# Relaxing stage-boundary waits: u stores, SSM output and state stores, the last shared-expert store, and the last table level

A Trainium2 kernel in raw Bass, reviewed for correctness before it was run.

## The reference

~~~python
import math
import jax, jax.numpy as jnp
from jax import lax
import numpy as np
D_MODEL = 1024
BATCH = 1
SEQ = 1024
DEPTH = 1
DEC_BATCH = 1
DEC_SEQ = 64
PAST_LEN = 512
CHUNK = 64
D_MIX = D_MODEL
D_SSM = D_MIX // 2
D_CONV = D_MIX - D_SSM
SSM_GROUP = 16
N_SSM_GROUPS = D_SSM // SSM_GROUP
SSM_STATE = 64
CONV_WIDTH = 3
CONV_HEADS = 8
D_PROJ = D_SSM + 3 * D_CONV
N_EXPERTS = 64
TOP_K = 6
N_EXPERT_GROUPS = 8
TOPK_GROUPS = 4
D_EXPERT = 256
D_SHARED = D_EXPERT
ROUTED_SCALE = 2.5
MOE_BLOCK = 128
DEEPNORM_ALPHA = (2.0 * DEPTH) ** 0.25
DEEPNORM_BETA = (8.0 * DEPTH) ** -0.25
LN_EPS = 1e-5
RMS_EPS = 1e-6
kernel_name = 'hybrid_s5_shortconv_moe_stream'
def layer_norm(x, g, b):
    xf = x.astype(jnp.float32)
    mu = xf.mean(-1, keepdims=True)
    var = jnp.square(xf - mu).mean(-1, keepdims=True)
    return ((xf - mu) * lax.rsqrt(var + LN_EPS) * g.astype(jnp.float32) + b.astype(jnp.float32)).astype(x.dtype)
def rms_norm(x, g):
    xf = x.astype(jnp.float32)
    return (xf * lax.rsqrt(jnp.mean(xf * xf, -1, keepdims=True) + RMS_EPS) * g.astype(jnp.float32)).astype(x.dtype)
def _complex_affine_combine(e1, e2):
    a1r, a1i, b1r, b1i = e1
    a2r, a2i, b2r, b2i = e2
    return (a2r * a1r - a2i * a1i,
            a2r * a1i + a2i * a1r,
            a2r * b1r - a2i * b1i + b2r,
            a2r * b1i + a2i * b1r + b2i)
def s5_ssm(u, h0_re, h0_im, lam_re, lam_im, log_dt, b_re, b_im, c_re, c_im, d_skip):
    bsz, l, _ = u.shape
    uf = u.astype(jnp.float32).reshape(bsz, l, N_SSM_GROUPS, SSM_GROUP)
    lr = lam_re.astype(jnp.float32)
    li = lam_im.astype(jnp.float32)
    dt = jnp.exp(log_dt.astype(jnp.float32))[:, None]
    mag = jnp.exp(lr * dt)
    ar = mag * jnp.cos(li * dt)
    ai = mag * jnp.sin(li * dt)
    den = lr * lr + li * li
    qr = ((ar - 1.0) * lr + ai * li) / den
    qi = (ai * lr - (ar - 1.0) * li) / den
    br_ = b_re.astype(jnp.float32)
    bi_ = b_im.astype(jnp.float32)
    bbar_r = qr[..., None] * br_ - qi[..., None] * bi_
    bbar_i = qr[..., None] * bi_ + qi[..., None] * br_
    bu_r = jnp.einsum('blgc,gpc->blgp', uf, bbar_r)
    bu_i = jnp.einsum('blgc,gpc->blgp', uf, bbar_i)
    h0r = h0_re.astype(jnp.float32)
    h0i = h0_im.astype(jnp.float32)
    bu_r = bu_r.at[:, 0].add(ar * h0r - ai * h0i)
    bu_i = bu_i.at[:, 0].add(ar * h0i + ai * h0r)
    a_r = jnp.broadcast_to(ar, bu_r.shape)
    a_i = jnp.broadcast_to(ai, bu_i.shape)
    _, _, hr, hi = lax.associative_scan(_complex_affine_combine, (a_r, a_i, bu_r, bu_i), axis=1)
    y = (jnp.einsum('blgp,gcp->blgc', hr, c_re.astype(jnp.float32))
         - jnp.einsum('blgp,gcp->blgc', hi, c_im.astype(jnp.float32))
         + d_skip.astype(jnp.float32).reshape(N_SSM_GROUPS, SSM_GROUP) * uf)
    return y.reshape(bsz, l, D_SSM), hr[:, -1], hi[:, -1]
def gated_short_conv(gate_b, gate_c, v, buf, conv_w):
    cv = gate_c * v
    full = jnp.concatenate([buf.astype(cv.dtype), cv], axis=1)
    l = v.shape[1]
    y = full[:, 0:l] * conv_w[0]
    for k in range(1, CONV_WIDTH):
        y = y + full[:, k:k + l] * conv_w[k]
    return gate_b * y, full[:, full.shape[1] - (CONV_WIDTH - 1):]
def token_mixing(h, h0_re, h0_im, conv_buf, w_in, lam_re, lam_im, log_dt, ssm_b_re, ssm_b_im,
                 ssm_c_re, ssm_c_im, ssm_d, w_glu, b_glu, conv_w, beta_ssm, beta_conv, w_out):
    p = h @ w_in
    u, gb, gc, v = jnp.split(p, [D_SSM, D_SSM + D_CONV, D_SSM + 2 * D_CONV], axis=-1)
    y_ssm, hT_re, hT_im = s5_ssm(u, h0_re, h0_im, lam_re, lam_im, log_dt, ssm_b_re, ssm_b_im,
                                 ssm_c_re, ssm_c_im, ssm_d)
    g = jax.nn.gelu(y_ssm)
    y_ssm = (g * jax.nn.sigmoid(g @ w_glu.astype(jnp.float32) + b_glu.astype(jnp.float32))).astype(h.dtype)
    y_conv, new_buf = gated_short_conv(gb, gc, v, conv_buf, conv_w)
    mixed = jnp.concatenate([rms_norm(y_ssm, beta_ssm), rms_norm(y_conv, beta_conv)], axis=-1)
    return mixed @ w_out, hT_re, hT_im, new_buf
def route(h, w_router, router_bias):
    t = h.shape[0]
    scores = jax.nn.sigmoid((h @ w_router).astype(jnp.float32))
    sel = scores + router_bias.astype(jnp.float32)
    per_group = N_EXPERTS // N_EXPERT_GROUPS
    grp_score = lax.top_k(sel.reshape(t, N_EXPERT_GROUPS, per_group), 2)[0].sum(-1)
    _, top_g = lax.top_k(grp_score, TOPK_GROUPS)
    gmask = jnp.any(top_g[..., None] == jnp.arange(N_EXPERT_GROUPS), axis=-2)
    masked = jnp.where(jnp.repeat(gmask, per_group, axis=-1), sel, -jnp.inf)
    _, top_e = lax.top_k(masked, TOP_K)
    w = jnp.take_along_axis(scores, top_e, axis=-1)
    w = w / jnp.sum(w, -1, keepdims=True) * ROUTED_SCALE
    return top_e, w
def routed_experts(h, top_e, top_w, w_gate, w_up, w_down):
    t, d = h.shape
    tk = t * TOP_K
    n_blocks = tk // MOE_BLOCK + N_EXPERTS
    rows = n_blocks * MOE_BLOCK
    flat_e = top_e.reshape(-1)
    flat_tok = jnp.repeat(jnp.arange(t, dtype=jnp.int32), TOP_K)
    flat_w = top_w.reshape(-1)
    order = jnp.argsort(flat_e)
    e_sorted = flat_e[order]
    counts = jnp.bincount(flat_e, length=N_EXPERTS)
    padded = (counts + MOE_BLOCK - 1) // MOE_BLOCK * MOE_BLOCK
    pad_end = jnp.cumsum(padded)
    pad_start = pad_end - padded
    start = jnp.cumsum(counts) - counts
    dest = pad_start[e_sorted] + jnp.arange(tk) - start[e_sorted]
    row_tok = jnp.full((rows,), t, jnp.int32).at[dest].set(flat_tok[order])
    row_w = jnp.zeros((rows,), flat_w.dtype).at[dest].set(flat_w[order])
    block_e = jnp.minimum(jnp.searchsorted(pad_end, jnp.arange(n_blocks) * MOE_BLOCK, side='right'),
                          N_EXPERTS - 1)
    h_pad = jnp.concatenate([h, jnp.zeros((1, d), h.dtype)], axis=0)
    def expert_block(args):
        tok, e = args
        xb = h_pad[tok]
        hid = jax.nn.silu(xb @ w_gate[e]) * (xb @ w_up[e])
        return hid @ w_down[e]
    yb = lax.map(expert_block, (row_tok.reshape(n_blocks, MOE_BLOCK), block_e))
    yb = yb.reshape(rows, d) * row_w[:, None].astype(yb.dtype)
    return jax.ops.segment_sum(yb, row_tok, num_segments=t + 1)[:t]
def moe_ffn(h, w_router, router_bias, w_gate, w_up, w_down, ws_gate, ws_up, ws_down):
    top_e, top_w = route(h, w_router, router_bias)
    routed = routed_experts(h, top_e, top_w, w_gate, w_up, w_down)
    shared = (jax.nn.silu(h @ ws_gate) * (h @ ws_up)) @ ws_down
    return routed.astype(h.dtype) + shared
def setup_inputs(seed: int = 0) -> dict:
    key = jax.random.key(seed)
    ks = list(jax.random.split(key, 40))
    nrm = lambda k, s: jax.random.normal(k, s, jnp.float32)
    L, G, P, E = DEPTH, N_SSM_GROUPS, SSM_STATE, N_EXPERTS
    inp = {}
    inp['x_prompt'] = nrm(ks[0], (BATCH, SEQ, D_MODEL))
    inp['x_sample'] = nrm(ks[1], (DEC_BATCH, DEC_SEQ, D_MODEL))
    inp['state_ssm_re'] = 0.3 * nrm(ks[2], (L, DEC_BATCH, G, P))
    inp['state_ssm_im'] = 0.3 * nrm(ks[3], (L, DEC_BATCH, G, P))
    inp['cache_conv'] = nrm(ks[4], (L, DEC_BATCH, CONV_WIDTH - 1, D_CONV))
    inp['ln_in_g'] = 1.0 + 0.02 * nrm(ks[5], (D_MODEL,))
    inp['ln_in_b'] = 0.02 * nrm(ks[6], (D_MODEL,))
    inp['w_in'] = nrm(ks[7], (L, D_MODEL, D_PROJ)) * D_MODEL ** -0.5
    inp['lam_re'] = -0.5 + 0.01 * nrm(ks[8], (L, G, P))
    inp['lam_im'] = jnp.pi * jnp.arange(P, dtype=jnp.float32) + 1e-3 * nrm(ks[9], (L, G, P))
    inp['log_dt'] = jax.random.uniform(ks[10], (L, G), jnp.float32, math.log(1e-3), math.log(1e-1))
    inp['ssm_b_re'] = nrm(ks[11], (L, G, P, SSM_GROUP)) * (2 * SSM_GROUP) ** -0.5
    inp['ssm_b_im'] = nrm(ks[12], (L, G, P, SSM_GROUP)) * (2 * SSM_GROUP) ** -0.5
    inp['ssm_c_re'] = nrm(ks[13], (L, G, SSM_GROUP, P)) * P ** -0.5
    inp['ssm_c_im'] = nrm(ks[14], (L, G, SSM_GROUP, P)) * P ** -0.5
    inp['ssm_d'] = nrm(ks[15], (L, D_SSM))
    inp['w_glu'] = nrm(ks[16], (L, D_SSM, D_SSM)) * D_SSM ** -0.5
    inp['b_glu'] = 0.02 * nrm(ks[17], (L, D_SSM))
    inp['conv_w'] = nrm(ks[18], (L, CONV_WIDTH, D_CONV)) * CONV_WIDTH ** -0.5
    inp['beta_ssm'] = 1.0 + 0.02 * nrm(ks[19], (L, D_SSM))
    inp['beta_conv'] = 1.0 + 0.02 * nrm(ks[20], (L, D_CONV))
    inp['w_out'] = nrm(ks[21], (L, D_MIX, D_MODEL)) * D_MIX ** -0.5 * DEEPNORM_BETA
    inp['ln1_g'] = 1.0 + 0.02 * nrm(ks[22], (L, D_MODEL))
    inp['ln1_b'] = 0.02 * nrm(ks[23], (L, D_MODEL))
    inp['w_router'] = nrm(ks[24], (L, D_MODEL, E)) * D_MODEL ** -0.5
    inp['router_bias'] = 0.01 * nrm(ks[25], (L, E))
    inp['w_gate'] = nrm(ks[26], (L, E, D_MODEL, D_EXPERT)) * D_MODEL ** -0.5
    inp['w_up'] = nrm(ks[27], (L, E, D_MODEL, D_EXPERT)) * D_MODEL ** -0.5
    inp['w_down'] = nrm(ks[28], (L, E, D_EXPERT, D_MODEL)) * D_EXPERT ** -0.5 * DEEPNORM_BETA
    inp['ws_gate'] = nrm(ks[29], (L, D_MODEL, D_SHARED)) * D_MODEL ** -0.5
    inp['ws_up'] = nrm(ks[30], (L, D_MODEL, D_SHARED)) * D_MODEL ** -0.5
    inp['ws_down'] = nrm(ks[31], (L, D_SHARED, D_MODEL)) * D_SHARED ** -0.5 * DEEPNORM_BETA
    inp['ln2_g'] = 1.0 + 0.02 * nrm(ks[32], (L, D_MODEL))
    inp['ln2_b'] = 0.02 * nrm(ks[33], (L, D_MODEL))
    return inp
def reference(x_prompt, x_sample, state_ssm_re, state_ssm_im, cache_conv, ln_in_g, ln_in_b,
              w_in, lam_re, lam_im, log_dt, ssm_b_re, ssm_b_im, ssm_c_re, ssm_c_im, ssm_d,
              w_glu, b_glu, conv_w, beta_ssm, beta_conv, w_out, ln1_g, ln1_b,
              w_router, router_bias, w_gate, w_up, w_down, ws_gate, ws_up, ws_down,
              ln2_g, ln2_b):
    hp = layer_norm(x_prompt, ln_in_g, ln_in_b)
    hs = layer_norm(x_sample, ln_in_g, ln_in_b)
    bp = hp.shape[0]
    n_prompt = hp.shape[0] * hp.shape[1]
    p_re, p_im, p_conv, s_re, s_im, s_conv = [], [], [], [], [], []
    for i in range(DEPTH):
        mix_w = (w_in[i], lam_re[i], lam_im[i], log_dt[i], ssm_b_re[i], ssm_b_im[i],
                 ssm_c_re[i], ssm_c_im[i], ssm_d[i], w_glu[i], b_glu[i], conv_w[i],
                 beta_ssm[i], beta_conv[i], w_out[i])
        zero_h = jnp.zeros((bp, N_SSM_GROUPS, SSM_STATE), jnp.float32)
        zero_buf = jnp.zeros((bp, CONV_WIDTH - 1, D_CONV), hp.dtype)
        mp, pr, pi, pc = token_mixing(hp, zero_h, zero_h, zero_buf, *mix_w)
        ms, sr, si, sc = token_mixing(hs, state_ssm_re[i], state_ssm_im[i], cache_conv[i], *mix_w)
        hp = layer_norm(DEEPNORM_ALPHA * hp + mp, ln1_g[i], ln1_b[i])
        hs = layer_norm(DEEPNORM_ALPHA * hs + ms, ln1_g[i], ln1_b[i])
        tokens = jnp.concatenate([hp.reshape(-1, D_MODEL), hs.reshape(-1, D_MODEL)], axis=0)
        f = moe_ffn(tokens, w_router[i], router_bias[i], w_gate[i], w_up[i], w_down[i],
                    ws_gate[i], ws_up[i], ws_down[i])
        hp = layer_norm(DEEPNORM_ALPHA * hp + f[:n_prompt].reshape(hp.shape), ln2_g[i], ln2_b[i])
        hs = layer_norm(DEEPNORM_ALPHA * hs + f[n_prompt:].reshape(hs.shape), ln2_g[i], ln2_b[i])
        p_re.append(pr); p_im.append(pi); p_conv.append(pc)
        s_re.append(sr); s_im.append(si); s_conv.append(sc)
    return (hp, hs, jnp.stack(p_re), jnp.stack(p_im), jnp.stack(p_conv),
            jnp.stack(s_re), jnp.stack(s_im), jnp.stack(s_conv))
_drawn_inputs = setup_inputs
def setup_inputs(seed=0):
    import zlib
    import numpy as np
    out = dict(_drawn_inputs(seed))
    spreads = {}
    factors = {'lam_re': 46.144, 'b_glu': 3.296, 'ln2_g': 20.464, 'ln2_b': 21.249}
    for name, (base, spread) in spreads.items():
        noise = np.random.default_rng([zlib.crc32(name.encode()), seed]).standard_normal(out[name].shape)
        drawn = base * np.exp(spread * noise) if base else spread * noise
        out[name] = __import__('jax').numpy.asarray(drawn.astype(out[name].dtype))
    for name, factor in factors.items():
        out[name] = (out[name] * factor).astype(out[name].dtype)
    return out
~~~

## The kernel before

This version passed the check below.

Parts that the change does not touch are left out, as marked.

~~~python
from contextlib import ExitStack
import numpy as np
import concourse.bass as bass
from concourse import mybir
ALU = mybir.AluOpType
ACT = mybir.ActivationFunctionType
F32 = mybir.dt.float32
F32R = mybir.dt.float32r
I32 = mybir.dt.int32
BF16 = mybir.dt.bfloat16
P = 128
D = 1024
KD = D // P
N_PROMPT = 1024
N_SAMPLE = 64
N_TOK = N_PROMPT + N_SAMPLE
N_TILES = (N_TOK + P - 1) // P
LAST_ROWS = N_TOK - (N_TILES - 1) * P
ROWS = N_TILES * P
D_HALF = 512
KH = D_HALF // P
GROUPS = 32
GC = 16
STATE = 64
GT = P // GC
T = 8
NK = N_TOK // T
NKP = N_PROMPT // T
N_EXP = 64
N_EGRP = 8
TOP_GROUPS = 4
TOP_K = 6
D_EXP = 256
ROUTED_SCALE = 2.5
IN_RING = 2
SPLIT_RING = 3
UP_SLOTS = 4
FIRST = 2
DN_SLOTS = 3
BEFORE = 6
SLOT_SETS = N_TILES + 1
SLOT_ROWS = N_EXP * SLOT_SETS * P
NO_SLOT = 131072
BIG, TAKEN = 3e38, -2e38
CW = 384
TOK_CHUNKS = [(0, CW), (CW, CW), (2 * CW, N_TOK - 2 * CW)]
ALPHA = 2.0 ** 0.25
LN_EPS = 1e-5
RMS_EPS = 1e-6
TWO_PI_HI = 6.28125
TWO_PI_MID = 0.0019350051879882812
TWO_PI_LO = 3.019915981956753e-07
ROUND = 12582912.0
PI_BELOW = 3.1415925
TRIPLES = [(0, 3), (3, 3), (6, 2)]
U_FIRST = 4
U_WIDE = 3
COLUMN = {"u": 0, "gb": KH, "gc": 2 * KH, "v": 3 * KH}
MIX_ORDER = [("v", 0), ("T", 0), ("gc", 0), ("v", 1), ("S", 0), ("gb", 0), ("Y", 0),
# ... lines 60 to 62 left out
TAB_LEVELS = 7
IN_TILES = [("u", c) for c in range(U_FIRST)] + [o for o in MIX_ORDER if o[0] in COLUMN]
class Names:
    pass
def chain(eng, own):
# ... lines 68 to 72 left out
    return link
def down_slot(e):
    return DN_SLOTS - 1 - e % DN_SLOTS
def bc(ap, axis, n):
# ... lines 77 to 79 left out
class Pools:
# ... lines 81 to 83 left out
    def sb(self, name, shape, dt=F32, side=None):
        return self.ctx.enter_context(self.nc.sbuf_tensor(f"{self.stage}_{name}", shape, dt, side=side))
    def ps(self, name, shape, dt=F32):
        return self.ctx.enter_context(self.nc.psum_tensor(f"{self.stage}_{name}", shape, dt))
    def sem(self, name):
        self.sems.append(self.nc.alloc_semaphore(f"{self.stage}_{name}"))
# ... lines 90 to 94 left out
def trunk_stage(nc, io, keep, co):
    with ExitStack() as ctx:
# ... lines 97 to 110 left out
        TURNS = 8
# ... lines 112 to 143 left out
        def _(sp):
# ... lines 145 to 174 left out
            for i in range(N_TILES):
                sp.wait_ge(s_h, i + 1)
                sp.dma_start(io.resid[i * P:(i + 1) * P, :], x[:, i, :]).then_inc(s_kept, 16)
                if i == 3:
                    weight(4)
            for c in range(U_FIRST):
                sp.wait_ge(s_uact, last_part[c] + 1)
                sp.dma_start(io.ud[c * P:(c + 1) * P, :], ut[:, c % U_WIDE, :]).then_inc(co.s_uout[c], 16)
                if c == U_WIDE - 1:
                    weight(5)
            sp.wait_ge(s_kept, 16 * N_TILES)
            sp.wait_ge(s_filled, 16)
            for c in range(U_FIRST):
                sp.wait_ge(co.s_uout[c], 16)
        @block.scalar
        def _(act):
            h0 = (io.state_ssm_re[0, 0], io.state_ssm_im[0, 0])
            lr = (io.lam_re[0],) * 2
            li = (io.lam_im[0],) * 2
            for k, (src, order) in enumerate((
                    (lr, (0, 1)), (li, (0, 1)), (h0, (0, 1)), (h0, (1, 0)))):
                slot = (0, 1, 3, 4)[k]
                for dst, s in dup(rows[:, slot, :], src, order):
# ... lines 198 to 212 left out
            def turned(i):
                for half in range(2):
                    n = 2 * i + half
                    act.wait_ge(s_tr, n + 1)
                    w = P if i < N_TILES - 1 else LAST_ROWS
                    act.activation(co.hT_h[:, 4 * half:4 * half + 4, i * P:i * P + w],
                                   pst[:, n % 3, :, 0:w], ACT.Copy).then_inc(s_ev, 1)
# ... lines 220 to 224 left out
            def u_out(n):
# ... lines 226 to 229 left out
                if c >= U_WIDE and ch == 0:
                    act.wait_ge(co.s_uout[c - U_WIDE], 16)
                act.activation(dst[:, lo // T:(lo + ln) // T, :],
                               pu[:, n % 3, 0:ln].rearrange("p (k s) -> p k s", s=T), ACT.Copy).then_inc(s_uact, 1)
# ... lines 234 to 489 left out
def mixing_stage(nc, io, keep, co):
    with ExitStack() as ctx:
# ... lines 492 to 495 left out
        SAMPLE = N_PROMPT + 2
        cacheT = m.sb("cacheT", [P, KH, 2])
        taps = m.sb("taps", [P, KH, 3])
        u = m.sb("u", [P, GT, NK])
        bt = m.sb("bt", [P, GT, P])
        btsw = m.sb("btsw", [P, GT, P])
        bp = m.sb("bp", [P, GT, P])
        c1 = m.sb("c1", [P, GT, (T + 1) * GC])
        c2 = m.sb("c2", [P, GT, T * GC])
        toep = m.sb("toep", [P, GT, P])
        kf = m.sb("kf", [GC, GT, 2 * T, GC])
        dd = m.sb("dd", [GC, GROUPS, GC])
        t1, t2 = m.sb("t1", [P, GT * (T + 1) * GC]), m.sb("t2", [P, GT * (T + 1) * GC])
        cos, sin, dec = (m.sb(n, [P, GT, NK]) for n in ("cos", "sin", "dec"))
        q1, q2 = keep.small[:, 0:GT * NKP // 2], keep.small[:, GT * NKP // 2:GT * NKP]
        w, g = (x[:, 0:GT * NK].rearrange("p (g k) -> p g k", g=GT) for x in (t1, t2))
        hc, hs = m.sb("hc", [P, GT, NK]), m.sb("hs", [P, GT, NK])
        y = m.sb("y", [P, GT, NK])
        fin = m.sb("fin", [P, 2, 2, GROUPS])
        swap = m.sb("swap", [P, P])
        fo = keep.small[0:GROUPS, 0:2 * P].rearrange("p (a b) -> p a b", a=2)
        proj = m.ps("proj", [P, 3, 512])
        sb = m.ps("ssm", [P, 4, 512])
        misc = m.ps("misc", [P, 512])
        s_small, s_const = m.sem("small"), m.sem("const")
        s_proj, s_pact, s_pdve = m.sem("proj"), m.sem("pact"), m.sem("pdve")
        s_uin, s_yout, s_ycout = m.sem("uin"), m.sem("yout"), m.sem("ycout")
        s_bp, s_bpt, s_bt, s_c, s_k, s_kev, s_kdma, s_toep = (
            m.sem(n) for n in ("bp", "bpt", "bt", "c", "k", "kev", "kdma", "toep"))
        s_tab, s_bu, s_app, s_hch, s_y, s_yev = (m.sem(n) for n in ("tab", "bu", "app", "hch", "y", "yev"))
        s_rot, s_cv, s_conv = m.sem("rot"), m.sem("cv"), m.sem("conv")
        s_cvout, s_fin, s_finp, s_finc, s_out = m.sem("cvout"), m.sem("fin"), m.sem("finp"), m.sem("finc"), m.sem("out")
        s_v, s_g = m.sem("vch"), m.sem("gch")
        block = ctx.enter_context(nc.Block())
        order, column = MIX_ORDER, COLUMN
        tiles = IN_TILES[U_FIRST:]
        emptied, act_n, dve_n = [], 0, 0
        for kind, _ in tiles:
            for _ in TOK_CHUNKS:
                if kind == "gc":
                    dve_n += 1
                    emptied.append((s_pdve, dve_n))
                else:
                    act_n += 1
                    emptied.append((s_pact, act_n))
        first = {o: 3 * i for i, o in enumerate(tiles)}
        pact_after = {o: emptied[first[o] + 2][1] for o in tiles}
        @block.sync
        def _(sp):
            def weight(i):
                kind, c = IN_TILES[i]
                sp.wait_ge(co.s_wl, i - IN_RING + 1)
                col = (column[kind] + c) * P
                sp.dma_start(co.win[:, i % IN_RING, :, :],
                             io.w_in[0].rearrange("(k p) n -> p k n", p=P)[:, :, col:col + P]).then_inc(
                                 co.s_w[i % IN_RING], 16)
            sent = [U_FIRST + 2]
            def weights(n):
                while sent[0] < min(n, len(IN_TILES)):
# ... lines 555 to 561 left out
            sp.dma_start(dd[:, :, :], io.ssm_d[0].rearrange("(g c) -> g c", c=GC).partition_broadcast(GC)).then_inc(s_small, 16)
            done = U_FIRST
            for kind, c in order:
                if kind in column:
                    done += 1
                if kind == "gb":
                    sp.wait_ge(s_conv, c + 1)
                    sp.dma_start(io.yc[c * P:(c + 1) * P, :], gb[:, :]).then_inc(s_ycout, 16)
                if kind == "T":
                    if c:
                        sp.wait_ge(s_y, 3 * c)
                    ud = io.ud[c * P:(c + 1) * P, :].rearrange("(g c) (s k) -> s c g k", g=GT, s=T)
                    for s in range(T):
                        sp.dma_start(u[GC * s:GC * (s + 1), :, :], ud[s]).then_inc(s_uin, 16)
                if kind == "S":
                    sp.wait_ge(s_kdma, c + 1)
                    for s in range(T):
                        sp.dma_start(toep[GC * s:GC * (s + 1), :, :].rearrange("p g (t c) -> p g t c", c=GC),
                                     kf[:, :, T - s:2 * T - s, :]).then_inc(s_toep, 16)
                if kind == "Y":
                    sp.wait_ge(s_yev, 3 * (c + 1))
                    yd = io.yd[c * P:(c + 1) * P, :].rearrange("(g c) (t k) -> t c g k", g=GT, t=T)
                    for s in range(T):
                        sp.dma_start(yd[s], y[GC * s:GC * (s + 1), :, :]).then_inc(s_yout, 16)
                weights(done + 3)
            n_out = 0
            sp.wait_ge(s_finc, 2)
            for k, (re, im) in enumerate(((io.out_ssm_re_p, io.out_ssm_im_p), (io.out_ssm_re_s, io.out_ssm_im_s))):
                sp.dma_start(re[0, 0], fo[:, k, 0:STATE]).then_inc(s_out, 16)
                sp.dma_start(im[0, 0], fo[:, k, STATE:P]).then_inc(s_out, 16)
                n_out += 2
            sp.wait_ge(s_out, 16 * n_out)
            sp.wait_ge(s_cvout, 16 * 4 * KH)
            sp.wait_ge(s_yout, 16 * T * KH)
            sp.wait_ge(s_ycout, 16 * KH)
        @block.scalar
        def _(act):
            def high(i):
                act.wait_ge(co.s_w[i % IN_RING], 16 * (i // IN_RING + 1))
                if i - SPLIT_RING >= U_FIRST:
                    act.wait_ge(s_proj, 3 * (i - SPLIT_RING - U_FIRST + 1))
                act.activation(co.win_h[:, i % SPLIT_RING, :, :], co.win[:, i % IN_RING, :, :], ACT.Copy).then_inc(co.s_wh, 1)
            high(U_FIRST + 1)
            for kind, c in order:
                if kind in column and IN_TILES.index((kind, c)) + 2 < len(IN_TILES):
                    high(IN_TILES.index((kind, c)) + 2)
                if kind in ("v", "gb"):
                    for (lo, ln) in TOK_CHUNKS:
# ... lines 610 to 612 left out
                        if kind == "v":
                            dst = v_sb[:, lo:lo + ln]
                            if c and lo == 0:
                                act.wait_ge(s_cv, c)
                        else:
                            dst = gb[:, lo:lo + ln]
                            if c and lo == 0:
# ... lines 620 to 628 left out
                        act.activation(btsw[:, 4 * h:4 * h + 4, 0:64], src[:, :, 64:128], ACT.Copy).then_inc(s_bt, 1)
                        act.activation(btsw[:, 4 * h:4 * h + 4, 64:128], src[:, :, 0:64], ACT.Copy).then_inc(s_bt, 1)
                if kind == "Y":
                    if c:
                        act.wait_ge(s_yout, 16 * T * c)
                    for j, (g0, gn) in enumerate(TRIPLES):
                        act.wait_ge(s_y, 3 * c + j + 1)
                        act.activation(y[:, g0:g0 + gn, :], sb[:, j, 0:gn * NK].rearrange("p (g k) -> p g k", g=gn),
                                       ACT.Copy).then_inc(s_yev, 1)
        @block.gpsimd
        def _(pool):
            link = chain(pool, s_g)
            link(pool.memset(cv[:, 0:2], 0.0))
            link(pool.memset(hc[:, :, 0:1], 0.0))
            link(pool.memset(hs[:, :, 0:1], 0.0))
            link(pool.memset(hs[:, :, NKP:NKP + 1], 0.0))
            link(pool.memset(swap[:, :], 0.0))
            link(pool.affine_select(out=swap[:, :], in_=swap[:, :], compare_op=ALU.not_equal, fill=-1.0,
                                    base=-64, pattern=[[-1, P]], channel_multiplier=1))
# ... lines 648 to 653 left out
            def new_cache(c):
                pool.wait_ge(s_cv, c + 1)
                with nc.allow_non_contiguous_dma(reason="a few columns"):
                    for dst, col in ((io.out_conv_p, N_PROMPT), (io.out_conv_s, N_TOK + 2)):
                        for k in range(2):
                            pool.dma_start(dst[0, 0, k, c * P:(c + 1) * P].rearrange("(p a) -> p a", a=1),
                                           cv[:, col + k:col + k + 1]).then_inc(s_cvout, 16)
            for c in range(KH):
                gs = slice(GT * c, GT * (c + 1))
                if c:
                    new_cache(c - 1)
# ... lines 665 to 677 left out
                link(pool.tensor_copy(cos[:, :, NKP:NK], cos[:, :, 0:NK - NKP]))
                pool.tensor_copy(sin[:, :, NKP:NK], sin[:, :, 0:NK - NKP]).then_inc(s_tab, 1)
                pool.wait_ge(s_tab, c + 1)
            new_cache(KH - 1)
        @block.tensor
        def _(pe):
            pn = 0
            for kind, c in order:
# ... lines 686 to 697 left out
                if kind == "T":
                    pe.wait_ge(s_bp, c + 1)
                    if c:
                        pe.wait_ge(s_yev, 3 * c)
                    for h in range(2):
                        for q in range(4):
# ... lines 704 to 728 left out
                if kind == "Y":
                    pe.wait_ge(s_toep, 16 * T * (c + 1))
                    pe.wait_ge(s_rot, c + 1)
                    for j, (g0, gn) in enumerate(TRIPLES):
# ... lines 733 to 737 left out
                        mm.then_inc(s_y, 1)
            pe.wait_ge(s_fin, KH)
            for k in range(2):
                pe.matmul(misc[0:GROUPS, k * P:(k + 1) * P], fin[:, k, 0, :], keep.ident[:, :], start=True, stop=False)
                mm = pe.matmul(misc[0:GROUPS, k * P:(k + 1) * P], fin[:, k, 1, :], swap[:, :], start=False, stop=True)
            mm.then_inc(s_finp, 1)
        @block.vector
        def _(v):
# ... lines 746 to 774 left out
            def lags(c):
                gs = slice(GT * c, GT * (c + 1))
                v.wait_ge(s_k, c + 1)
                v.wait_ge(s_const, 1)
                if c:
                    v.wait_ge(s_toep, 16 * T * c)
                for h in range(2):
                    cp = v.tensor_copy(kf[:, 4 * h:4 * h + 4, T:2 * T, :],
                                       sb[0:GC, 2 + h, :].rearrange("p (g s c) -> p g s c", g=4, s=T))
                cp.then_inc(s_kev, 1)
                v.wait_ge(s_kev, c + 1)
                tt(kf[:, :, T, :], kf[:, :, T, :], dd[:, gs, :], ALU.add).then_inc(s_kdma, 1)
            def last_level(c):
                gs = slice(GT * c, GT * (c + 1))
                n = 1 << TAB_LEVELS - 1
                er, ei = (bc(x[:, gs, TAB_LEVELS - 1], 2, n) for x in (co.er, co.eis))
                a, b = (x[:, 0:GT * n].rearrange("p (g k) -> p g k", g=GT) for x in (t1, t2))
                tt(a, cos[:, :, 0:n], er, ALU.mult)
                link(tt(b, sin[:, :, 0:n], ei, ALU.mult))
                link(tt(cos[:, :, n:2 * n], a, b, ALU.subtract))
                tt(a, sin[:, :, 0:n], er, ALU.mult)
                link(tt(b, cos[:, :, 0:n], ei, ALU.mult))
                link(tt(sin[:, :, n:2 * n], a, b, ALU.add))
            def scan(c):
                gs = slice(GT * c, GT * (c + 1))
                v.wait_ge(s_tab, c + 1)
                last_level(c)
                for j, (g0, gn) in enumerate(TRIPLES):
                    a, b = (0, 1) if j % 2 == 0 else (2, 3)
                    v.wait_ge(s_bu, 3 * c + j + 1)
                    x1 = t1[:, g0 * NK:(g0 + gn) * NK].rearrange("p (g k) -> p g k", g=gn)
                    x2 = t2[:, g0 * NK:(g0 + gn) * NK].rearrange("p (g k) -> p g k", g=gn)
                    pa = sb[:, a, 0:gn * NK].rearrange("p (g k) -> p g k", g=gn)
                    pb = sb[:, b, 0:gn * NK].rearrange("p (g k) -> p g k", g=gn)
                    tt(x1, pa, cos[:, g0:g0 + gn, :], ALU.mult)
                    link(tt(x2, pb, sin[:, g0:g0 + gn, :], ALU.mult), s_hch)
                flat = [x[:, 0:GT * NK].rearrange("p (g k) -> p g k", g=GT) for x in (t1, t2)]
                link(tt(w[:, :, :], flat[0], flat[1], ALU.add))
                link(tt(w[:, :, NKP], w[:, :, NKP], co.ah0[:, gs], ALU.add))
# ... lines 814 to 818 left out
                for dst, tab in ((hc, cos), (hs, sin)):
                    tt(dst[:, :, 1:NKP], g[:, :, 0:NKP - 1], tab[:, :, 0:NKP - 1], ALU.mult)
                    tt(dst[:, :, NKP + 1:NK], g[:, :, NKP:NK - 1], tab[:, :, NKP:NK - 1], ALU.mult)
                for k, last in enumerate((NKP - 1, NK - 1)):
                    tt(fin[:, k, 0, gs], g[:, :, last], cos[:, :, last], ALU.mult)
                    f = tt(fin[:, k, 1, gs], g[:, :, last], sin[:, :, last], ALU.mult)
                link(f, s_app)
                link(v.tensor_copy(hc[:, :, NKP], co.h0[:, gs]), s_rot)
                for k in range(2):
                    f = ts(fin[:, k, 1, gs], fin[:, k, 1, gs], co.sign[:, 0:1], None, ALU.mult)
                link(f, s_fin)
            def gate(c):
                for j, (lo, ln) in enumerate(TOK_CHUNKS):
                    i = first[("gc", c)] + j
                    v.wait_ge(s_proj, i + 1)
                    if j == 0:
                        v.wait_ge(s_pact, pact_after[("v", c)])
                        if c:
                            v.wait_ge(s_cvout, 16 * 4 * c)
                    for a, b, shift in ((lo, min(lo + ln, N_PROMPT), 2), (max(lo, N_PROMPT), lo + ln, 4)):
                        if a < b:
# ... lines 840 to 853 left out
            def low_w(i):
                v.wait_ge(co.s_wh, i + 1)
                tt(co.win_l[:, i % SPLIT_RING, :, :], co.win[:, i % IN_RING, :, :],
                   co.win_h[:, i % SPLIT_RING, :, :].bitcast(F32), ALU.subtract).then_inc(co.s_wl, 1)
            low_w(U_FIRST + 1)
            for kind, c in order:
                if kind in column and IN_TILES.index((kind, c)) + 2 < len(IN_TILES):
                    low_w(IN_TILES.index((kind, c)) + 2)
                if kind == "T":
                    coefficients(c)
                if kind == "S":
                    lags(c)
                    scan(c)
                if kind == "gc":
                    gate(c)
                if kind == "gb":
                    conv(c)
            v.wait_ge(s_finp, 1)
            v.tensor_copy(fo[:, :, :].rearrange("p a b -> p (a b)"), misc[0:GROUPS, 0:2 * P]).then_inc(s_finc, 2)
def output_stage(nc, io, keep, rt):
    with ExitStack() as ctx:
# ... lines 875 to 884 left out
        rt.raw_up = rt.pool.sb("raw_up", [P, UP_SLOTS, 2, KD, D_EXP], F32, "right")
        rt.raw_dn = rt.pool.sb("raw_dn", [P, DN_SLOTS, 2, D], F32, "right")
        project_stage(nc, io, keep, w, rt)
def project_stage(nc, io, keep, w, rt):
    with ExitStack() as ctx:
        m = Pools(nc, ctx, "proj")
        gT, ycT = keep.gT, keep.ycT
        lng, lnb = rt.raw_dn[:, 0, 0, :], rt.raw_dn[:, 0, 1, :]
        in_h, in_l = m.sb("in_h", [P, 2, KD, P], F32R), m.sb("in_l", [P, 2, KD, P], F32R)
        res = m.sb("res", [P, D])
        x, ax = rt.raw_dn[:, down_slot(0), :, :], rt.raw_dn[:, down_slot(1), :, :]
        w_rt = m.sb("w_rt", [P, KD, N_EXP])
        stats = m.sb("stats", [P, 2, 6])
# ... lines 898 to 900 left out
        NE, NG = N_EXP, N_EGRP
# ... lines 902 to 971 left out
        LAST = N_TILES - 1
        glu = [(ch, mo) for ch in range(len(TOK_CHUNKS)) for mo in range(KH)]
        N_CH = len(TOK_CHUNKS)
        passes = [(ch, c) for c in range(KH) for ch in range(N_CH)]
        y_parts = [(c, lo, ln) for c in range(KH) for lo, ln in TOK_CHUNKS]
        SUMS = 3
        groups = [slice(N_TILES // SUMS * g, N_TILES // SUMS * (g + 1)) for g in range(SUMS)]
        SHARED = [tuple(t[:, 2 * k:2 * k + 2, :] for t in (in_raw, w.in_h, w.in_l)) for k in range(KD // 2)]
        SHARED += [tuple(t[:, k, :] for t in (dn_raw, w.dn_h, w.dn_l)) for k in range(2)]
        N_UP = KD // 2
# ... lines 982 to 990 left out
        def _(sp):
            def store(j):
                sp.wait_ge(s_out, j + 1)
                q = N_TILES + j
                sp.dma_start(io.acc[0][j * P:(j + 1) * P, :], ax[:, q % 2, :]).then_inc(s_acc[q % 2], 16)
            def finished(i):
                sp.wait_ge(s_x, i + 1)
                sp.dma_start(io.tok[i * P:(i + 1) * P, :], x[:, i % 2, :]).then_inc(s_tok[i % 2], 16)
                sp.wait_ge(s_ax, i + 1)
                sp.dma_start(io.acc[1][i * P:(i + 1) * P, :], ax[:, i % 2, :]).then_inc(s_acc[i % 2], 16)
            def shared_weights():
                sp.wait_ge(s_wlo, KD)
# ... lines 1003 to 1014 left out
            for c in range(KH):
                sp.dma_start(gT[:, c, 0:N_TOK], io.yd[c * P:(c + 1) * P, :]).then_inc(s_y[c], 16)
                sp.dma_start(w_glu[:, c, :], io.w_glu[0, c * P:(c + 1) * P, :]).then_inc(s_wg[c], 16)
            with nc.allow_non_contiguous_dma(reason="per-channel rows"):
# ... lines 1019 to 1035 left out
                if i == 1:
                    shared_weights()
            sp.sem_inc(rt.up_in[1], 32)
            sp.sem_inc(rt.down_in[1], 16)
            sp.wait_ge(s_po, 2 * N_TILES)
            prefetch(0)
            finished(LAST)
            store(0)
            prefetch(1)
            for j in range(1, N_TILES):
                store(j)
                if j == 3:
                    prefetch(2)
                if j == 5:
                    prefetch(3)
        @block.scalar
        def _(act):
            def gelu(ch, c):
                lo, ln = TOK_CHUNKS[ch]
# ... lines 1055 to 1067 left out
            def square(n):
# ... lines 1069 to 1071 left out
                if n >= 3:
                    act.wait_ge(s_added, added(n - 2))
                dst = ssq[:, 0, lo:lo + ln] if mo == 0 else sq[:, n % 2, 0:ln]
                act.activation(dst, gT[:, mo, lo:lo + ln], ACT.Square).then_inc(s_sq, 1)
            def square_y(n):
# ... lines 1077 to 1148 left out
            def shared(j):
                act.wait_ge(s_pd, j + 1)
                q = N_TILES + j
                act.wait_ge(s_acc[q % 2], 16 * (q // 2))
                act.activation(ax[:, q % 2, :].rearrange("p (h n) -> p h n", h=2), po[:, 1, :, :], ACT.Copy).then_inc(s_out, 1)
            act.wait_ge(s_ready, 1)
            for ch, c in passes:
# ... lines 1156 to 1212 left out
        def _(pool):
# ... lines 1214 to 1222 left out
                                    pattern=[[1, P]], channel_multiplier=-1))
            link(pool.iota(dst[:, 0, :], pattern=[[0, TOP_K]], base=0, channel_multiplier=1))
            link(pool.tensor_copy(row[:, :], dst[:, 0, :]))
            link(pool.memset(sel[:, NE:], BIG))
            link(pool.memset(gs[:, NG:], BIG))
            link(pool.memset(top_g[:, :], BIG))
            link(pool.memset(top_e[:, :], BIG))
            link(pool.iota(even_i[:, :], pattern=[[2, 64]], base=0, channel_multiplier=0))
            link(pool.tensor_scalar(evens[:, :], even_i[:, :], 0.5, None, ALU.add))
            link(pool.iota(base_i, pattern=[[1, NE]], base=0, channel_multiplier=0))
            link(pool.tensor_copy(expert[:, :], base_i))
            link(pool.iota(base_i, pattern=[[-P * SLOT_SETS, NE]], base=NO_SLOT, channel_multiplier=0))
            pool.tensor_copy(base[:, :], base_i).then_inc(s_const, 1)
            def put(i):
                pool.wait_ge(s_dst, i + 1)
                for k in range(TOP_K):
                    pool.indirect_dma_start(out=io.slots, in_=pay[:, i, k, :], in_offset=None,
                                            out_offset=bass.IndirectOffsetOnAxis(ap=dst[:, i, k:k + 1], axis=0),
                                            bounds_check=bound, oob_is_err=False).then_inc(s_put, 16)
# ... lines 1242 to 1255 left out
            for n in range(FIRST):
                pool.indirect_dma_start(out=rt.raw_dn[:, down_slot(0), n, :], out_offset=None, in_=io.tok,
                                        in_offset=bass.IndirectOffsetOnAxis(ap=rt.idx[:, n:n + 1], axis=0),
                                        bounds_check=last_token, oob_is_err=False).then_inc(rt.first_in[n], 16)
        @block.tensor
        def _(pe):
# ... lines 1262 to 1370 left out
            def down(j):
                pe.wait_ge(s_hl, j + 1)
                if j:
                    pe.wait_ge(s_out, j)
                else:
                    pe.wait_ge(s_z, 2 * N_TILES)
# ... lines 1377 to 1709 left out
def expert_stage(nc, io, keep, rt):
    with ExitStack() as ctx:
# ... lines 1712 to 1758 left out
        HEAD = 4
# ... lines 1760 to 1767 left out
        def over_blocks(eng, body):
# ... lines 1769 to 1771 left out
            with eng.Fori(HEAD - 2, early + (BEFORE - 4), 2) as b:
                for u in (2, 3):
                    body(b + u, u % 2, True)
            return early + (BEFORE - 2), early + (BEFORE - 1), early + (BEFORE - 3), early + (BEFORE - 4)
        def at(n):
            return slice(n, n + 1) if isinstance(n, int) else bass.ds(n, 1)
        def entry(eng, k, n, top):
            return eng.value_load(rt.tab[0:1, k, at(n)], min_val=0, max_val=top)
        def arrivals(eng, n):
            top = 8 * N_EXP + 16
            return [eng.value_load(rt.tab[0:1, k, at(n)], min_val=16, max_val=top) for k in (IN0, IN1)]
        @block.sync
        def _(sp):
            def gate_up(e, slot, odd, until):
# ... lines 1786 to 1789 left out
                sp.sem_inc(sp_go, 1)
                for half, src in enumerate((w_g, w_u)):
                    sp.dma_start(raw_up[:, slot, half, :, :],
                                 src[bass.ds(expert, 1)].rearrange("a p k n -> (a p) k n")).then_inc(up_in[odd], 16)
            def down(e, slot, odd, until):
                expert = entry(sp, ORDER, e, N_EXP - 1)
                wait(sp, dn_l_done, until)
                sp.sem_inc(sp_go, 1)
                wait(sp, down_in[odd], e * 8 + 8 * odd)
                sp.sem_inc(sp_go, 1)
                sp.dma_start(raw_dn[:, slot, :, :], w_d[bass.ds(expert, 1)].rearrange("a p k n -> (a p) k n")).then_inc(down_in[odd], 16)
            def ends(e):
                return entry(sp, ENDS, e, P)
            LAG = DN_SLOTS
            LOOP = UP_SLOTS * DN_SLOTS
            peeled = N_EXP - (N_EXP - 2 * LAG) // LOOP * LOOP
            for k in range(2):
                sp.wait_ge(rt.stored[k], 16 * N_TILES)
            down(1, down_slot(1), 1, 0)
            sp.wait_ge(x_turned, FIRST)
            down(0, down_slot(0), 0, 0)
            for e in range(UP_SLOTS, peeled):
                if e == UP_SLOTS + 1:
                    down(2, down_slot(2), 0, 0)
                if e >= LAG + DN_SLOTS:
                    down(e - LAG, down_slot(e - LAG), (e - LAG) % 2, ends(e - LAG - DN_SLOTS))
                gate_up(e, e % UP_SLOTS, e % 2, ends(e - UP_SLOTS))
            with sp.Fori(peeled, N_EXP - LOOP + 1, LOOP) as b:
                for u in range(LOOP):
                    e = peeled + u
                    down(b + (u - LAG), down_slot(e - LAG), (e - LAG) % 2, ends(b + (u - LAG - DN_SLOTS)))
                    gate_up(b + u, e % UP_SLOTS, e % 2, ends(b + (u - UP_SLOTS)))
            for e in range(N_EXP - LAG, N_EXP):
                down(e, down_slot(e), e % 2, ends(e - DN_SLOTS))
            early = sp.value_load(rt.tab[0:1, ENDS, N_EXP:N_EXP + 1], min_val=N_EXP - BEFORE, max_val=P - 8 - BEFORE)
            second, last = early + (BEFORE - 2), early + (BEFORE - 1)
# ... lines 1826 to 1832 left out
            EARLY = 3
            def load_first(i):
                sp.dma_start(first_acc[i], io.acc[0][i * P:(i + 1) * P, :]).then_inc(s_x[i], 16)
            for i in range(EARLY):
                load_first(i)
            wait(sp, added[1], dma_count(last, 1))
            sp.sem_inc(sp_go, 1)
            for i in range(N_TILES):
                sp.dma_start(total[i], io.acc[1][i * P:(i + 1) * P, :]).then_inc(s_x[i], 16)
                if EARLY <= i + EARLY - 1 < N_TILES:
                    load_first(i + EARLY - 1)
            for i in range(N_TILES):
                sp.wait_ge(s_y, i + 1)
                if i < N_TILES - 1:
                    sp.dma_start(io.out_y_p[0, i * P:(i + 1) * P, :], total[i]).then_inc(s_out, 16)
                else:
                    sp.dma_start(io.out_y_s[0], total[i][0:LAST_ROWS, :]).then_inc(s_out, 16)
            sp.wait_ge(s_out, 16 * N_TILES)
        @block.scalar
        def _(act):
# ... lines 1853 to 1876 left out
            def y_out(n, par):
                wait(act, down_done, n + 1)
                wait(act, added[par], dma_count(n - 2, par) if not isinstance(n, int) else 16 * (n // 2))
                act.activation(y[:, par, :].rearrange("p (h n) -> p h n", h=2), p_dn[:, :, :], ACT.Copy).then_inc(y_act, 1)
            def x_high(n, par):
# ... lines 1882 to 1966 left out
        def _(pool):
# ... lines 1968 to 1977 left out
            def scatter(n, par):
                if isinstance(n, int) and n == 0:
                    for k in range(2):
                        pool.wait_ge(rt.stored[k], 16 * N_TILES)
                wait(pool, y_act, n + 1)
                pool.tensor_copy(idx_s[:, par:par + 1], rt.idx[:, at(n)]).then_inc(index_s, 1)
# ... lines 1984 to 2185 left out
def build(nc, args):
# ... lines 2187 to 2198 left out
    io.ln2_b, io.out_y_p, io.out_y_s = args["ln2_b"], args["out_y_p"], args["out_y_s"]
    io.out_ssm_re_p, io.out_ssm_im_p, io.out_conv_p = args["out_ssm_re_p"], args["out_ssm_im_p"], args["out_conv_p"]
    io.out_ssm_re_s, io.out_ssm_im_s, io.out_conv_s = args["out_ssm_re_s"], args["out_ssm_im_s"], args["out_conv_s"]
    def dram(name, shape):
        return nc.dram_tensor(name, shape, F32, kind="Internal").ap()
    io.resid = dram("resid", (ROWS, D))
    io.ud = dram("ud", (D_HALF, N_TOK))
    io.yd = dram("yd", (D_HALF, N_TOK))
    io.yc = dram("yc", (D_HALF, N_TOK))
    io.slots = dram("slots", (SLOT_ROWS, 2))
    io.tok = dram("tok", (ROWS, D))
    io.acc = [dram("acc0", (ROWS, D)), dram("acc1", (ROWS, D))]
    with ExitStack() as ctx:
        m = Pools(nc, ctx, "keep")
# ... lines 2213 to 2215 left out
        with ExitStack() as moe:
            r = Pools(nc, moe, "rt")
            rt = Names()
            rt.pool = r
            rt.idx = keep.small[:, 0:P].bitcast(I32)
            rt.wgt = keep.small[:, P:2 * P]
            rt.tab = keep.small[0:1, 2 * P:8 * P].bitcast(I32).rearrange("p (k n) -> p k n", k=6)
            rt.up_in = [r.sem("up_in0"), r.sem("up_in1")]
            rt.down_in = [r.sem("down_in0"), r.sem("down_in1")]
            rt.first_in = [r.sem(f"first_in{k}") for k in range(FIRST)]
            rt.stored = [r.sem("stored0"), r.sem("stored1")]
            with ExitStack() as first:
                f = Pools(nc, first, "co")
                co = Names()
                co.hT_h, co.hT_l = f.sb("hT_h", [P, KD, N_TOK], F32R), f.sb("hT_l", [P, KD, N_TOK], F32R)
                co.win_h, co.win_l = (f.sb(n, [P, SPLIT_RING, KD, P], F32R) for n in ("win_h", "win_l"))
                co.s_wh, co.s_wl = f.sem("wh"), f.sem("wl")
                co.sign = f.sb("sign", [P, 1])
                co.pr = f.sb("pr", [P, GROUPS, T + 1])
                co.pi = f.sb("pi", [P, GROUPS, T + 1])
                co.prs = f.sb("prs", [P, GROUPS, T + 1])
# ... lines 2237 to 2241 left out
                co.csw = f.sb("csw", [P, KH * P])
                co.h0 = f.sb("h0", [P, GROUPS])
                co.ah0 = f.sb("ah0", [P, GROUPS])
                co.er = f.sb("er", [P, GROUPS, 7])
                co.eis = f.sb("eis", [P, GROUPS, 7])
                co.win = f.sb("win", [P, IN_RING, KD, P])
                co.s_w = [f.sem(f"w{i}") for i in range(IN_RING)]
                co.s_uout = [f.sem(f"uout{c}") for c in range(KH)]
                co.decay = f.sb("decay", [P, GROUPS])
                trunk_stage(nc, io, keep, co)
                mixing_stage(nc, io, keep, co)
            with ExitStack() as half:
                h = Pools(nc, half, "keep")
                keep.gT, keep.ycT = h.sb("gT", [P, KH, ROWS]), h.sb("ycT", [P, KH, ROWS])
                output_stage(nc, io, keep, rt)
            expert_stage(nc, io, keep, rt)
    return
_INS = ['x_prompt', 'x_sample', 'state_ssm_re', 'state_ssm_im', 'cache_conv', 'ln_in_g', 'ln_in_b', 'w_in', 'lam_re',
        'lam_im', 'log_dt', 'ssm_b_re', 'ssm_b_im', 'ssm_c_re', 'ssm_c_im', 'ssm_d', 'w_glu', 'b_glu', 'conv_w',
        'beta_ssm', 'beta_conv', 'w_out', 'ln1_g', 'ln1_b', 'w_router', 'router_bias', 'w_gate', 'w_up', 'w_down',
        'ws_gate', 'ws_up', 'ws_down', 'ln2_g', 'ln2_b']
_OUTS = [("out_y_p", (1, 1024, 1024)), ("out_y_s", (1, 64, 1024)),
         ("out_ssm_re_p", (1, 1, 32, 64)), ("out_ssm_im_p", (1, 1, 32, 64)), ("out_conv_p", (1, 1, 2, 512)),
         ("out_ssm_re_s", (1, 1, 32, 64)), ("out_ssm_im_s", (1, 1, 32, 64)), ("out_conv_s", (1, 1, 2, 512))]
def kernel(**inputs):
    import numpy as _np
# ... lines 2268 to 2272 left out
    for name in _INS:
        a = _np.ascontiguousarray(inputs[name])
        arrays[f"in_{name}_dram"] = a
        args[name] = nc.dram_tensor(f"in_{name}_dram", a.shape, _mybir.dt.from_np(a.dtype), kind="ExternalInput").ap()
    for name, shape in _OUTS:
        args[name] = nc.dram_tensor(f"{name}_dram", shape, _mybir.dt.from_np(_np.dtype("float32")),
# ... lines 2279 to 2283 left out
~~~

## The change

The change shortens the tails of the trunk, mixing and output stages by moving DMA-completion waits to the later points where the data is used. The waits for the `ud` stores move to the first `u` load. The state stores move to the ACT queue, and a semaphore that outlives the stage guards them. The last `acc[0]` store is issued at the start of the expert stage. The final `yd` rows are split across the SP and ACT queues, and `last_level` runs before `lags` so the Vector engine fills time it spent waiting on PE.

~~~diff
--- before.py
+++ after.py
@@ -183,10 +183,8 @@
                 if c == U_WIDE - 1:
                     weight(5)
             sp.wait_ge(s_kept, 16 * N_TILES)
             sp.wait_ge(s_filled, 16)
-            for c in range(U_FIRST):
-                sp.wait_ge(co.s_uout[c], 16)
         @block.scalar
         def _(act):
             h0 = (io.state_ssm_re[0, 0], io.state_ssm_im[0, 0])
             lr = (io.lam_re[0],) * 2
@@ -523,9 +521,9 @@
         s_bp, s_bpt, s_bt, s_c, s_k, s_kev, s_kdma, s_toep = (
             m.sem(n) for n in ("bp", "bpt", "bt", "c", "k", "kev", "kdma", "toep"))
         s_tab, s_bu, s_app, s_hch, s_y, s_yev = (m.sem(n) for n in ("tab", "bu", "app", "hch", "y", "yev"))
         s_rot, s_cv, s_conv = m.sem("rot"), m.sem("cv"), m.sem("conv")
-        s_cvout, s_fin, s_finp, s_finc, s_out = m.sem("cvout"), m.sem("fin"), m.sem("finp"), m.sem("finc"), m.sem("out")
+        s_cvout, s_fin, s_finp, s_finc = m.sem("cvout"), m.sem("fin"), m.sem("finp"), m.sem("finc")
         s_v, s_g = m.sem("vch"), m.sem("gch")
         block = ctx.enter_context(nc.Block())
         order, column = MIX_ORDER, COLUMN
         tiles = IN_TILES[U_FIRST:]
@@ -539,8 +537,10 @@
                     act_n += 1
                     emptied.append((s_pact, act_n))
         first = {o: 3 * i for i, o in enumerate(tiles)}
         pact_after = {o: emptied[first[o] + 2][1] for o in tiles}
+        def yd_rows(c):
+            return io.yd[c * P:(c + 1) * P, :].rearrange("(g c) (t k) -> t c g k", g=GT, t=T)
         @block.sync
         def _(sp):
             def weight(i):
                 kind, c = IN_TILES[i]
@@ -569,8 +569,11 @@
                     sp.dma_start(io.yc[c * P:(c + 1) * P, :], gb[:, :]).then_inc(s_ycout, 16)
                 if kind == "T":
                     if c:
                         sp.wait_ge(s_y, 3 * c)
+                    if c == 0:
+                        for k in range(KH):
+                            sp.wait_ge(co.s_uout[k], 16)
                     ud = io.ud[c * P:(c + 1) * P, :].rearrange("(g c) (s k) -> s c g k", g=GT, s=T)
                     for s in range(T):
                         sp.dma_start(u[GC * s:GC * (s + 1), :, :], ud[s]).then_inc(s_uin, 16)
                 if kind == "S":
@@ -579,19 +582,11 @@
                         sp.dma_start(toep[GC * s:GC * (s + 1), :, :].rearrange("p g (t c) -> p g t c", c=GC),
                                      kf[:, :, T - s:2 * T - s, :]).then_inc(s_toep, 16)
                 if kind == "Y":
                     sp.wait_ge(s_yev, 3 * (c + 1))
-                    yd = io.yd[c * P:(c + 1) * P, :].rearrange("(g c) (t k) -> t c g k", g=GT, t=T)
-                    for s in range(T):
-                        sp.dma_start(yd[s], y[GC * s:GC * (s + 1), :, :]).then_inc(s_yout, 16)
+                    for s in range(T if c < KH - 1 else T // 2):
+                        sp.dma_start(yd_rows(c)[s], y[GC * s:GC * (s + 1), :, :]).then_inc(s_yout, 16)
                 weights(done + 3)
-            n_out = 0
-            sp.wait_ge(s_finc, 2)
-            for k, (re, im) in enumerate(((io.out_ssm_re_p, io.out_ssm_im_p), (io.out_ssm_re_s, io.out_ssm_im_s))):
-                sp.dma_start(re[0, 0], fo[:, k, 0:STATE]).then_inc(s_out, 16)
-                sp.dma_start(im[0, 0], fo[:, k, STATE:P]).then_inc(s_out, 16)
-                n_out += 2
-            sp.wait_ge(s_out, 16 * n_out)
             sp.wait_ge(s_cvout, 16 * 4 * KH)
             sp.wait_ge(s_yout, 16 * T * KH)
             sp.wait_ge(s_ycout, 16 * KH)
         @block.scalar
@@ -634,8 +629,15 @@
                     for j, (g0, gn) in enumerate(TRIPLES):
                         act.wait_ge(s_y, 3 * c + j + 1)
                         act.activation(y[:, g0:g0 + gn, :], sb[:, j, 0:gn * NK].rearrange("p (g k) -> p g k", g=gn),
                                        ACT.Copy).then_inc(s_yev, 1)
+            act.wait_ge(s_yev, 3 * KH)
+            for s in range(T // 2, T):
+                act.dma_start(yd_rows(KH - 1)[s], y[GC * s:GC * (s + 1), :, :]).then_inc(s_yout, 16)
+            act.wait_ge(s_finc, 2)
+            for k, (re, im) in enumerate(((io.out_ssm_re_p, io.out_ssm_im_p), (io.out_ssm_re_s, io.out_ssm_im_s))):
+                act.dma_start(re[0, 0], fo[:, k, 0:STATE]).then_inc(co.s_states, 16)
+                act.dma_start(im[0, 0], fo[:, k, STATE:P]).then_inc(co.s_states, 16)
         @block.gpsimd
         def _(pool):
             link = chain(pool, s_g)
             link(pool.memset(cv[:, 0:2], 0.0))
@@ -786,8 +788,9 @@
                 tt(kf[:, :, T, :], kf[:, :, T, :], dd[:, gs, :], ALU.add).then_inc(s_kdma, 1)
             def last_level(c):
                 gs = slice(GT * c, GT * (c + 1))
                 n = 1 << TAB_LEVELS - 1
+                v.wait_ge(s_tab, c + 1)
                 er, ei = (bc(x[:, gs, TAB_LEVELS - 1], 2, n) for x in (co.er, co.eis))
                 a, b = (x[:, 0:GT * n].rearrange("p (g k) -> p g k", g=GT) for x in (t1, t2))
                 tt(a, cos[:, :, 0:n], er, ALU.mult)
                 link(tt(b, sin[:, :, 0:n], ei, ALU.mult))
@@ -796,10 +799,8 @@
                 link(tt(b, cos[:, :, 0:n], ei, ALU.mult))
                 link(tt(sin[:, :, n:2 * n], a, b, ALU.add))
             def scan(c):
                 gs = slice(GT * c, GT * (c + 1))
-                v.wait_ge(s_tab, c + 1)
-                last_level(c)
                 for j, (g0, gn) in enumerate(TRIPLES):
                     a, b = (0, 1) if j % 2 == 0 else (2, 3)
                     v.wait_ge(s_bu, 3 * c + j + 1)
                     x1 = t1[:, g0 * NK:(g0 + gn) * NK].rearrange("p (g k) -> p g k", g=gn)
@@ -861,8 +862,9 @@
                     low_w(IN_TILES.index((kind, c)) + 2)
                 if kind == "T":
                     coefficients(c)
                 if kind == "S":
+                    last_level(c)
                     lags(c)
                     scan(c)
                 if kind == "gc":
                     gate(c)
@@ -1041,9 +1043,9 @@
             prefetch(0)
             finished(LAST)
             store(0)
             prefetch(1)
-            for j in range(1, N_TILES):
+            for j in range(1, LAST):
                 store(j)
                 if j == 3:
                     prefetch(2)
                 if j == 5:
@@ -1228,8 +1230,9 @@
             link(pool.memset(top_g[:, :], BIG))
             link(pool.memset(top_e[:, :], BIG))
             link(pool.iota(even_i[:, :], pattern=[[2, 64]], base=0, channel_multiplier=0))
             link(pool.tensor_scalar(evens[:, :], even_i[:, :], 0.5, None, ALU.add))
+            pool.wait_ge(rt.states, 16 * 4)
             link(pool.iota(base_i, pattern=[[1, NE]], base=0, channel_multiplier=0))
             link(pool.tensor_copy(expert[:, :], base_i))
             link(pool.iota(base_i, pattern=[[-P * SLOT_SETS, NE]], base=NO_SLOT, channel_multiplier=0))
             pool.tensor_copy(base[:, :], base_i).then_inc(s_const, 1)
@@ -1802,8 +1805,11 @@
                 return entry(sp, ENDS, e, P)
             LAG = DN_SLOTS
             LOOP = UP_SLOTS * DN_SLOTS
             peeled = N_EXP - (N_EXP - 2 * LAG) // LOOP * LOOP
+            last_out = 2 * N_TILES - 1
+            sp.dma_start(io.acc[0][(N_TILES - 1) * P:N_TILES * P, :],
+                         raw_dn[:, down_slot(1), last_out % 2, :]).then_inc(rt.stored[last_out % 2], 16)
             for k in range(2):
                 sp.wait_ge(rt.stored[k], 16 * N_TILES)
             down(1, down_slot(1), 1, 0)
             sp.wait_ge(x_turned, FIRST)
@@ -2223,8 +2229,9 @@
             rt.up_in = [r.sem("up_in0"), r.sem("up_in1")]
             rt.down_in = [r.sem("down_in0"), r.sem("down_in1")]
             rt.first_in = [r.sem(f"first_in{k}") for k in range(FIRST)]
             rt.stored = [r.sem("stored0"), r.sem("stored1")]
+            rt.states = r.sem("states")
             with ExitStack() as first:
                 f = Pools(nc, first, "co")
                 co = Names()
                 co.hT_h, co.hT_l = f.sb("hT_h", [P, KD, N_TOK], F32R), f.sb("hT_l", [P, KD, N_TOK], F32R)
@@ -2247,8 +2254,9 @@
                 co.win = f.sb("win", [P, IN_RING, KD, P])
                 co.s_w = [f.sem(f"w{i}") for i in range(IN_RING)]
                 co.s_uout = [f.sem(f"uout{c}") for c in range(KH)]
                 co.decay = f.sb("decay", [P, GROUPS])
+                co.s_states = rt.states
                 trunk_stage(nc, io, keep, co)
                 mixing_stage(nc, io, keep, co)
             with ExitStack() as half:
                 h = Pools(nc, half, "keep")
~~~

## The check

The check is the build for the chip, then a run in the instruction-level simulator with its race detector on. The run must end, and the outputs must be finite and agree with the reference within bounds. The ways it can end:

A. it passes
B. a data race: two accesses to the same memory (SBUF, PSUM or DRAM) that nothing orders, a PSUM bank conflict among them
C. a semaphore race: a wait that different increments can meet, or an increment or clear that is not ordered with a wait and can change what the wait sees
D. deadlock or hang: instructions wait on each other for ever, whether the build finds the cycle, the simulator stops, or the run times out
E. NaN or inf turns up in an output or on the way
F. wrong values: finite, but they differ from the reference by more than the check allows
G. a read of memory that was never written or still holds another tile's data, or an access out of bounds
H. the build refuses the kernel: no space, an operand or instruction that the hardware rules do not allow, or a check of the builder such as low-precision accumulation
I. the chip stops the program with an error

## The review, before the run

**`ut` and the `ud` stores (least trusted).** SP issues `sp.dma_start(io.ud[...], ut[:, c % U_WIDE, :]).then_inc(co.s_uout[c], 16)` four times.
- The old trunk ended with `sp.wait_ge(co.s_uout[c], 16)` for every c. That wait did two jobs: `io.ud` had landed, and `ut` was no longer being read.
- The new wait sits on SP at `("T", 0)`, just before the `u` loads. This covers the DRAM read-after-write on `io.ud`.
- It does not cover the SBUF source. Inside the trunk only ACT waits, and only for `s_uout[0]` when slot 0 is reused. Chunks 1, 2 and 3 can still be reading all three slots when the trunk's block ends.

Whether that matters depends on where `ut` lives; its allocation is not shown.
- `ut` holds 3 × 1088 × 4 = 13,056 B per partition.
- `co` holds about 117 KB: hT 69.6, win_h/win_l 24.6, win 8.2, the rest tables.
- `keep` adds about 5 KB.
- Mixing takes about 89 KB: 76 KB listed, plus roughly 13 KB for `v_sb`, `gb` and `cv`.
- The total is about 211 KB of the usable space, about 208 KiB, that the Trainium skill's SBUF page gives. No 13 KB remains outside mixing's tensors, so `ut` almost certainly shares bytes with them.

Several mixing writers start with no wait on `s_uout` itself:
- Pool at once runs `pool.memset(cv[:, 0:2], 0.0)`, the `hc`/`hs` column memsets and the `swap` memset.
- SP loads `dd` before it reaches `T`.
- DVE runs `coefficients(0)`, behind its own wait for `s_small`.
- ACT evacuates `v_sb` behind `s_proj` and the `co.s_w` waits of `high`.

`u`, `toep`, `y`, `gb` and `fin` are naturally ordered after SP's new wait. No 13 KB stretch of the allocation consists of those alone. The engine barrier at the block's end does not complete these SP DMAs; the Trainium skill's DMA page says only the full semaphore count shows that a DMA has finished. A late DMA read of `ut` against a mixing write is therefore unordered. The last store moves about 557 KB, so it can really be in flight.

**`fo` and `s_states`.** `fo` is `keep.small`, which outlives mixing. Four DMAs give 64, and `pool.wait_ge(rt.states, 16 * 4)` precedes `base_i`, which looks like a view of `keep.small`. The later `rt.idx`/`rt.wgt` copies are on DVE, behind a chain (`s_lists`, then `s_turned`) that starts on Pool after this wait. `rt.tab` uses columns from 256, outside `fo`. Safe as far as shown.

**`y` and `s_yout`.** For c = 3, SP sends s = 0..3 and ACT sends s = 4..7 after `act.wait_ge(s_yev, 3 * KH)`. The total is 4 × 8 × 16 = 512, which SP waits for before the stage ends. ACT's earlier wait of 384 can only be met by c = 0..2. Safe.

**Last `acc[0]` store.** q = 17 has parity 1.
- `stored[1]` gets 4 `finished` plus j = 0, 2, 4, 6 in the output stage, then this one: 9 × 16 = 144.
- `stored[0]` gets 5 + 4 = 9.
- The source `raw_dn[:, down_slot(1), 1, :]` is the old `ax` slot and lives in `rt`. `down(1, ...)` overwrites it only after both `stored` waits.
- The dropped `s_out` wait now relies on the block boundary to order ACT's write, as other stage-crossing data does.

**`last_level` before `lags`.** The `s_tab` wait moved with it. Scratch `t1`/`t2` is DVE-only in the code shown, and the reads and writes are linked before `scan` reuses it. `lags` touches `kf` and PSUM banks 2 and 3, which are disjoint. Nothing visible makes pool's tables wait for `lags(c)`, so no cycle appears.

**Deadlock.** ACT's trailing `s_finc` wait needs PE and DVE, and neither then waits for ACT. SP's `s_yout` wait needs ACT stores that are issued before that wait. Safe.

**Shapes and numerics.** `yd_rows` is the same view as before, and the arithmetic is unchanged.

Chances: A 0.27, B 0.62, C 0.03, D 0.02, E 0.01, F 0.02, G 0.02, H 0.01, I 0.00.
Forecast: B

## The result

The version failed with a data race.

~~~text
RaceCondition: Single-core race (core 0)
WRITE(mix_dd) without proper synchronization with prior op READ(trunk_ut) that updates co_uout1 to 16, but this WRITE only waited on co_uout1 >= 0. Both are SDMA packets (numbered per (queue, engine) ring, over the whole run, in the order their producers registered them): prior is packets on HWDGE queue of SP (qSPDynamicHW) engines 0,1,2,3,4,5,6,7,8,9,10,11,12,13,14,15 (#33 on engine 0); current is packets on HWDGE queue of SP (qSPDynamicHW) engines 0,1,2,3,4,5,6,7,8,9,10,11,12,13,14,15 (#42 on engine 0): the two DMAs spray these bytes over their engines differently (or the simulator does not  [cut]
Prior Instruction I-100 :  SP DMACopy wait:S[trunk_uact]>=8 out=[dt.float32@ud_set+139264:[[1088, 128], [1, 1088]]] in=[dt.float32@trunk_ut_set+1088:[[3264, 128], [1, 1088]]] queue=qSPDynamicHW mode=Copy oob_is_err=True cce_op=AluOpType.bypass single_packet=False ant_dge_precooked=True  update:S[co_uout1]+=16
Current Instruction I-1014 :  SP DMACopy out=[dt.float32@mix_dd_set:[[512, 16], [1, 512]]] in=[dt.float32@in_ssm_d_dram_set:[[0, 16], [1, 512]]] queue=qSPDynamicHW mode=Copy oob_is_err=True cce_op=AluOpType.bypass single_packet=False ant_dge_precooked=True  update:S[mix_small]+=16
~~~

## The repair

A later version passed the same check. Against the failing version:

~~~diff
--- before.py
+++ after.py
@@ -178,18 +178,20 @@
                 if i == 3:
                     weight(4)
             for c in range(U_FIRST):
                 sp.wait_ge(s_uact, last_part[c] + 1)
                 sp.dma_start(io.ud[c * P:(c + 1) * P, :], ut[:, c % U_WIDE, :]).then_inc(co.s_uout[c], 16)
                 if c == U_WIDE - 1:
                     weight(5)
             sp.wait_ge(s_kept, 16 * N_TILES)
             sp.wait_ge(s_filled, 16)
+            for c in range(U_FIRST - 1):
+                sp.wait_ge(co.s_uout[c], 16)
         @block.scalar
         def _(act):
             h0 = (io.state_ssm_re[0, 0], io.state_ssm_im[0, 0])
             lr = (io.lam_re[0],) * 2
             li = (io.lam_im[0],) * 2
             for k, (src, order) in enumerate((
                     (lr, (0, 1)), (li, (0, 1)), (h0, (0, 1)), (h0, (1, 0)))):
                 slot = (0, 1, 3, 4)[k]
                 for dst, s in dup(rows[:, slot, :], src, order):
~~~

## Why

The trunk stage stores four `u` chunks from a three-slot SBUF ring:

`sp.dma_start(io.ud[c * P:(c + 1) * P, :], ut[:, c % U_WIDE, :]).then_inc(co.s_uout[c], 16)`

Before the change, SP ended the trunk by waiting for all four `co.s_uout[c]`. Those waits proved two things: that `io.ud` had landed in DRAM, and that the DMAs had stopped reading `ut`. The second matters because the mixing stage allocates its own tensors after the trunk's tensors are released.

The change moved the waits to SP's `if c == 0:` branch under `("T", 0)`. That still orders the `io.ud` stores before the `u` loads. It no longer orders the `ut` reads before earlier writes of the mixing stage.

One such write comes from SP itself, before its loop over `order`:

`sp.dma_start(dd[:, :, :], io.ssm_d[0]...partition_broadcast(GC)).then_inc(s_small, 16)`

The tool names exactly this pair.
- The prior read is `trunk_ut_set+1088` into `ud_set+139264`. Offset 1088 is slot 1, and 139264 = 128 × 1088, so it is the store of chunk 1.
- The current write is `mix_dd_set`, so `dd` was given bytes that slot 1 had held.
- `this WRITE only waited on co_uout1 >= 0` means that no wait on that semaphore precedes it. SP reaches the wait for 16 only later, at `("T", 0)`.

Sharing the SP queue did not help. The message gives as the reason that the two DMAs spray these bytes over their engines differently, or an alternative about the simulator that is cut.

The repair puts this back at the end of SP's trunk program:

`for c in range(U_FIRST - 1):` / `sp.wait_ge(co.s_uout[c], 16)`

This waits for chunks 0, 1 and 2. The wait for chunk 1 removes the reported pair. The wait for chunk 2 does the same for slot 2. These are real completion waits, so they cure the race on those slots.

The wait for chunk 0 adds little. ACT already runs `act.wait_ge(co.s_uout[c - U_WIDE], 16)` before it refills slot 0 for chunk 3, and SP's store of chunk 3 waits for that ACT work through `s_uact`.

The repair leaves chunk 3 unwaited at the end of the trunk. Chunk 3 reads slot 0 (3 % 3 = 0), and its completion is still awaited only at `("T", 0)`. The repaired version passed, so the checker found no unordered write over slot 0. The code shown does not settle why: the bytes of slot 0 may go only to tensors first written after that wait, or other waits may order the writers. In the first case it depends on the layout, and a reordered allocation could bring the race back (not run). Waiting for all four would not depend on it, at the cost of the time that moving this wait was meant to save.

The repair touches nothing else. The moved state stores, the split `yd` rows, the late `acc[0]` store and the earlier `last_level` are all in the passing version and have nothing to do with this failure.

## On a chip

It could do harm: if an engine still has queued a part of the chunk 1 store whose source bytes `dd` covers when another engine writes those bytes, that part reads `dd` values and `io.ud` is wrong, with no error. This rests on the Trainium skill's page "DMA: Bandwidth & Descriptors", by which nothing orders DMAs across the 16 engines. How likely such a lag is here, with the chunk 2 and 3 stores issued in between, is not shown.

## The review in hindsight

The deciding step was "That wait did two jobs: `io.ud` had landed, and `ut` was no longer being read", followed by the finding that the new wait "does not cover the SBUF source". The review then listed mixing writers ahead of that wait, and "SP loads `dd` before it reaches `T`" is the very write the tool reported. The overlap was inferred by adding up sizes, since the allocation of `ut` is left out, and the report confirmed it.

One emphasis differed from the report. "The last store moves about 557 KB, so it can really be in flight" points at chunk 3. The tool reported chunk 1, and the repair leaves chunk 3 without a wait at the end of the trunk yet passes. The checker asks whether a wait orders the two accesses, not which transfer is likeliest to be late, so each slot needed its own question: which mixing tensors cover it.

## What to carry to other kernels

When a DMA completion wait is moved later, list everything it protected, including the destination's readers and later writers and the next writers of the source buffer. At a stage boundary those writers include every tensor that may be given the released bytes, under any name. Issuing both DMAs from the same queue does not replace the wait when the two spray the shared bytes over their engines differently. Check each slot of a ring by itself, since only some may be covered by tensors that are written early.
